# A change to a kernel

A Trainium2 kernel in raw Bass. Each change is traced through the code before it is run; then its result is given, and at the end why.

## The inputs

From the reference program:

~~~python
D_MODEL = 1024
BATCH = 1
SEQ = 512
DEPTH = 1
CTX_LEN = 256
GRID_W = 64
D_MIX = D_MODEL
HEAD_DIM = 64
ATT_HEADS = 8
ATT_KV_HEADS = 2
GQA_GROUP = ATT_HEADS // ATT_KV_HEADS
D_ATT = ATT_HEADS * HEAD_DIM
D_ATT_KV = ATT_KV_HEADS * HEAD_DIM
ATT_SCALE = HEAD_DIM ** -0.5
ROPE_THETA = 10000.0
ROPE_PAIRS = HEAD_DIM // 4
Q_BLOCK = 128
RWKV_HEADS = 8
RWKV_HEAD = 64
D_RWKV = RWKV_HEADS * RWKV_HEAD
D_DECAY_LORA = 64
D_AAA_LORA = 64
D_GATE_LORA = 128
D_RWKV_IN = 3 * D_RWKV + D_DECAY_LORA + D_AAA_LORA + D_GATE_LORA
D_IN = D_ATT + 2 * D_ATT_KV + D_RWKV_IN
ATT_CUTS = (D_ATT, D_ATT + D_ATT_KV, D_ATT + 2 * D_ATT_KV)
RWKV_CUTS = (D_RWKV, 2 * D_RWKV, 3 * D_RWKV, 3 * D_RWKV + D_DECAY_LORA,
             3 * D_RWKV + D_DECAY_LORA + D_AAA_LORA)
N_EXPERTS = 16
CAPACITY_FACTOR = 2
D_EXPERT = D_MODEL
N_MOD = 6
LN_EPS = 1e-5
RMS_EPS = 1e-6
GN_EPS = 64e-5
L2_EPS = 1e-12
ALPHA = (2.0 * DEPTH) ** 0.25
BETA = (8.0 * DEPTH) ** -0.25
DEPTH_2 = 2
N_HEADS_DIL = 6
def setup_inputs(seed=0):
    out = dict(first_inputs(seed))
    for name, value in second_inputs(seed + 1).items():
        if name != "x":
            out[name + "_2"] = value
    return out
def setup_inputs(seed=0):
    import zlib
    import numpy as np
    out = dict(_drawn_inputs(seed))
    spreads = {}
    factors = {'q_gain': 8.0,
     'k_gain': 8.0,
     'decay_up': 8.0,
     'lnx_g': 4.031,
     'lnx_b': 8.0,
     'diff_subln_gain_2': 4.851}
    for name, (base, spread) in spreads.items():
        noise = np.random.default_rng([zlib.crc32(name.encode()), seed]).standard_normal(out[name].shape)
        drawn = base * np.exp(spread * noise) if base else spread * noise
        out[name] = __import__('jax').numpy.asarray(drawn.astype(out[name].dtype))
    for name, factor in factors.items():
        out[name] = (out[name] * factor).astype(out[name].dtype)
    return out
~~~

## The kernel

This version passes the check below. Parts that the changes do not touch are left out, as marked.

~~~python
from contextlib import ExitStack
import math
import numpy as np
import concourse.bass as bass
from concourse import mybir
F32 = mybir.dt.float32
F32R = mybir.dt.float32r
ALU = mybir.AluOpType
ACT = mybir.ActivationFunctionType
AX = mybir.AxisListType
P = 128
D = 1024
KD = D // P
T, TC = 512, 256
NT, NTC = T // P, TC // P
# ... lines 16 to 19 left out
NE, CAP = 16, 64
# ... lines 21 to 78 left out
    def past(self, *key):
        lane, n = self.known.get(key, ("pe", 0))
        assert not self.final or key in self.known, key
        return self.sems[lane], n
class Lane:
    def __init__(self, name, engine, sem, marks):
        self.name, self.engine, self.sem, self.marks = name, engine, sem, marks
        self.wait_ge = engine.wait_ge
        self.n = 0
    def did(self, ins, *key):
        self.n += 1
        if key:
            self.marks.now[key] = (self.name, self.n)
# ... lines 92 to 95 left out
def build(nc, a, out, known, final, upto, debug):
    ctx = ExitStack()
    marks = Marks(known, final)
    with ctx:
# ... lines 100 to 105 left out
        arena = ctx.enter_context(nc.sbuf_tensor("arena", [P, ARENA - RING_WORDS], F32))
        twins = {}
        def parts_of(name, off, words):
            if name not in twins:
                twins[name] = nc.alloc_sbuf_tensor_at(name, [P, words], F32R, offset=arena_at + 4 * off)
            t = twins[name]
            def view(at, *shape):
                assert off <= at and at + int(np.prod(shape)) <= off + words
                return shaped(t[:, at - off:at - off + int(np.prod(shape))], shape)
            return view
        banks = ctx.enter_context(nc.psum_tensor("banks", [P, 8, 512], F32))
# ... lines 117 to 122 left out
        def region(off, *shape):
            n = int(np.prod(shape))
            if off < RING_WORDS:
                assert off + n <= RING_WORDS, (off, shape)
                return shaped(ring[:, off:off + n], shape)
            assert off + n <= ARENA, (off, shape)
            return shaped(arena[:, off - RING_WORDS:off - RING_WORDS + n], shape)
        ring_r = parts_of("ring_r", 0, RING_WORDS)
# ... lines 131 to 151 left out
        past = marks.past
        V, S, TE, G = nc.vector, nc.scalar, nc.tensor, nc.gpsimd
        views = {"final_x": None}
        def program(l_):
# ... lines 156 to 219 left out
            def split(l, name, v, unit, depth):
# ... lines 221 to 226 left out
                    l.did(S.activation(hi, x_, ACT.Copy).then_inc(l.sem, 1), name, "hi", v)
                else:
                    l.wait_ge(*past(name, "hi", v))
                    l.did(V.tensor_tensor(lo, x_, hi, ALU.subtract).then_inc(l.sem, 1), name, "lo", v)
            def three(view, parts, start=True, stop=True):
# ... lines 232 to 234 left out
                return [("m", view, x_, y_, start and i == 0, stop and i == len(ms) - 1) for i, (x_, y_) in enumerate(ms)]
            def products(name, groups, act_extra=None, dve_extra=None, pool_fn=None, units=(), depth=2, fence=True, before=None, presplit=0, begun=None):
# ... lines 237 to 240 left out
                def f_pe(l):
                    for i, g in enumerate(groups):
                        if g is None:
                            continue
                        if i >= 8:
                            l.wait_ge(*past(name, "read", i - 8 if groups[i - 8] else i - 16))
# ... lines 247 to 259 left out
                        for j, m in enumerate(ms):
# ... lines 261 to 273 left out
                        if "behind" in g:
                            g["behind"](l)
                def reader(who):
                    def f(l):
# ... lines 278 to 280 left out
                        for i, g in enumerate(groups):
# ... lines 282 to 291 left out
                                g["read"](l, banks[:, i % 8, :])
                                l.name_last(name, "read", i)
                            if who == "dve" and "then" in g:
                                g["then"](l)
                        extra = act_extra if who == "act" else dve_extra
                        if extra:
# ... lines 298 to 308 stand in the diff
                def read(l, bank):
                    if l is act:
                        l.did(S.activation(dst, view(bank), ACT.Copy).then_inc(l.sem, 1))
                    else:
                        l.did(V.tensor_copy(dst, view(bank)).then_inc(l.sem, 1))
                return read
            def acc(view, pairs):
                n = len(pairs)
                return [("m", view, x, y, i == 0, i == n - 1) for i, (x, y) in enumerate(pairs)]
# ... lines 318 to 330 left out
            def norm_stage(name, src, dst, tiles, need, affine=None, into=None):
# ... lines 332 to 335 left out
                def f_dve(l):
# ... lines 337 to 349 left out
                    for i in range(tiles):
                        l.did(V.tensor_scalar(dst(i), src(i), mv[:, i, 0:1], rs[:, i:i + 1], ALU.subtract, ALU.mult).then_inc(l.sem, 1))
# ... lines 352 to 484 left out
            mods = Mods("mods1", list(enumerate(first_mods)), *front_mod)
# ... lines 486 to 541 left out
            in_mix_r, in_hT_r = parts_of("mix_r", mixT_at, KD * T), parts_of("in_hT_r", w_in_hT, KD * NALL)
            m.at += -m.at % 8
            in_r = parts_of("in_r", m.at, KD * TC + 4096)
# ... lines 545 to 551 left out
            groups, units = [], []
# ... lines 553 to 559 left out
            for c0 in (0, 256, 512):
                u, hi, lo, n = unit(c0, 256)
                for t in range(NTA if c0 == 512 else NT):
                    dst = qkv[:, t, c0:c0 + 256] if t < NT else kvc[:, t - NT, :]
                    groups.append({"loads": [n], "unit": u, "by": "act", "read": copy_out(dst, lambda b: b[:, 0:256]),
                                   "mms": three(lambda b: b[:, 0:256], [
                                       (h_parts(k, t * P, (t + 1) * P), (hi[:, k, :], lo[:, k, :])) for k in range(KD)])})
            groups, whole = groups[8:], groups[:8]
            groups[4]["after"] = [("h", "ctx_lo", 3)]
            for i in range(4):
                groups[i]["after"] = [("h", "read", 1, i)]
            for j in range(NRW):
                u, hi, lo, n = unit(768 + j * P, P)
                for t0, t1, o in ((0, T, 1), (T, NALL, 3)):
# ... lines 574 to 578 left out
                    groups.append({"loads": [n], "unit": u, "by": "act", "read": read,
                                   "mms": three(lambda b, n=t1 - t0: b[:, 0:n], [
                                       ((hi[:, k, :], lo[:, k, :]), h_parts(k, t0, t1)) for k in range(KD)])})
                groups[-1]["then"] = lambda l, j=j: shift(l, j)
# ... lines 583 to 595 left out
            def w_lo(l, u):
                x_, lo, hi, _ = units[u]
                l.wait_ge(*past("w_in", "hi", u))
                l.did(V.tensor_tensor(lo, x_, hi, ALU.subtract).then_inc(l.sem, 1), "w_in", "lo", u)
# ... lines 600 to 679 left out
            def h_dve(l):
# ... lines 681 to 689 left out
                for k in range(KD):
# ... lines 691 to 694 left out
                    l.did(V.tensor_tensor(h_lo[:, k, lat], hT[:, k, lat], h_hi_of(k, 0, T), ALU.subtract).then_inc(l.sem, 1), "h", "lo", k)
# ... lines 696 to 698 left out
                for c in range(4):
# ... lines 700 to 705 left out
                    l.did(V.tensor_tensor(h_lo[:, ks, ctxs], hT[:, ks, ctxs], ctx_hi[:, ks, :], ALU.subtract).then_inc(l.sem, 1), "h", "ctx_lo", c)
# ... lines 707 to 711 left out
            products("w_in", groups, units=units, fence=False, presplit=3)
            pass
            def attention(name, pairs, width, score, val, dst, scale, bufs, bias=None, lam=None, need=(), mid=None, pool_fn=None,
# ... lines 715 to 725 left out
                groups = lambda k: range((2 * n_key[steps[k][1]] + 3) // 4)
# ... lines 727 to 732 left out
                for k in range(N):
                    for g in groups(k):
# ... lines 735 to 742 left out
                def scores(l, k, which=(0, 1)):
# ... lines 744 to 751 left out
                    both = [[(sc_view(u, s, width(units[u][1]))[:, c:c + n], q, kk)
                             for s, pieces in enumerate(score(*units[u])) for q, kk, c, n in pieces]
# ... lines 754 to 764 left out
                            l.did(ins.then_inc(l.sem, 1), name, "S", 2 * k + v)
# ... lines 766 to 771 left out
                def f_pe(l):
                    if not prior:
                        first_scores(l)
                    def unread(k):
                        b, c = tb_of[k, 0]
                        if nset == 1:
                            return
                        if c >= 3:
                            l.wait_ge(*past(name, "T", *by_cnt[c - 3]))
                        elif prior and k == 0:
                            prior["turn"](l)
                        for i in range(3):
                            TE.matmul(banks[:, b, 0:P], ident, ident, start=True, stop=True)
# ... lines 785 to 790 left out
                    def turn(k):
                        unread(k)
# ... lines 793 to 796 left out
                        for g in groups(k):
# ... lines 798 to 800 left out
                            for m, (v, j) in enumerate(tiles(k)[4 * g:4 * g + 4]):
                                ins = TE.transpose(banks[:, b, m * P:(m + 1) * P], sb(2 * k + v)[:, j * P:(j + 1) * P], ident)
                            l.did(ins.then_inc(l.sem, 1), name, "turned", k, g)
                    def values(k):
# ... lines 805 to 809 left out
                        for g in groups(k):
# ... lines 811 to 818 left out
                    for k in range(N + 2):
# ... lines 820 to 835 left out
                        if 2 <= k <= N:
                            unread(k - 1)
# ... lines 838 to 847 left out
                def f_dve(l):
# ... lines 849 to 869 left out
                    if bias is None:
                        for k in range(N + 1):
# ... lines 872 to 876 left out
                            if k < N:
                                for u in (2 * k, 2 * k + 1):
                                    l.wait_ge(*past(name, "S", u))
                                    if u >= NB:
                                        l.wait_ge(*past(name, "turned", (u - NB) // 2, groups((u - NB) // 2)[-1]))
# ... lines 882 to 884 left out
                    for u in range(2 * N + lag):
                        if u < 2 * N:
# ... lines 887 to 889 left out
                            if u >= NB:
                                k = (u - NB) // 2
                                l.wait_ge(*past(name, "turned", k, groups(k)[-1]))
# ... lines 893 to 914 left out
                def f_act(l):
# ... lines 916 to 928 left out
                    def evac(k):
                        for g in groups(k):
# ... lines 931 to 937 left out
                                               banks[:, tb_of[k, g][0], 0:m * P], ACT.Copy).then_inc(l.sem, 1), name, "T", k, g)
# ... lines 939 to 973 left out
            def part_two():
# ... lines 975 to 993 left out
                def qk_dve(l):
# ... lines 995 to 1027 left out
                    for t in range(NT):
# ... lines 1029 to 1038 left out
                        l.did(V.tensor_tensor(t1, r1, r2, ALU.subtract).then_inc(l.sem, 1))
# ... lines 1040 to 1057 left out
                def turn_qk(first_scores):
                    def f_pe(l):
# ... lines 1060 to 1068 left out
                        for p in range(4):
# ... lines 1070 to 1073 left out
                            for t in range(NT):
                                for e, h in enumerate(PAIRED[p]):
# ... lines 1076 to 1135 left out
            def part_three():
# ... lines 1137 to 1347 left out
                def over_act(l, ts, ready, name):
                    l.wait_ge(*ready)
                    l.did(S.activation(sq[:, :, ts], sq[:, :, ts], ACT.Ln).then_inc(l.sem, 1))
                    l.wait_ge(*l.own())
                    l.did(S.activation(sq[:, :, ts], sq[:, :, ts], ACT.Exp, scale=-0.5).then_inc(l.sem, 1), ro, name)
                def kkn_scaled(l, ts, ready):
                    l.wait_ge(*ready)
                    l.did(V.tensor_tensor(kkn[:, :, ts], kkn[:, :, ts], sq[:, :, ts], ALU.mult).then_inc(l.sem, 1), "kkn", ts.start)
# ... lines 1356 to 1431 left out
                D_ = lambda n: base.at + n * D
# ... lines 1433 to 1469 left out
                def mean_dve(l, t):
# ... lines 1471 to 1475 left out
                    l.did(V.tensor_tensor(heads8(ytm[:, t, :]), heads8(ytm[:, t, :]), over8(mu8[:, t, :]), ALU.subtract).then_inc(l.sem, 1),
# ... lines 1477 to 1507 left out
                def step(n):
# ... lines 1509 to 1512 left out
                    def step_pe(l):
                        def own_products(d):
# ... lines 1515 to 1521 left out
                            for j in range(4):
                                for h, hs in enumerate(halves64):
# ... lines 1524 to 1526 left out
                        def gram(q):
# ... lines 1528 to 1537 left out
                            for e in range(2):
                                for h, hs in enumerate(halves64):
# ... lines 1540 to 1616 left out
                        def for_w(k, d):
# ... lines 1618 to 1623 left out
                            for q in range(4 * d, 4 * d + 4):
                                if k:
                                    TE.matmul(banks[:, d, js(q)], RA(k, d)[:, q % 4, 0:P], state[:, d, q % 4, :], start=True, stop=False)
                                for h, hs in enumerate(halves64):
# ... lines 1628 to 1630 left out
                        def for_u(k, d):
# ... lines 1632 to 1636 left out
                            for q in range(4 * d, 4 * d + 4):
                                for h, hs in enumerate(halves64):
# ... lines 1639 to 1641 left out
                        def for_y(k, d):
# ... lines 1643 to 1646 left out
                            for q in range(4 * d, 4 * d + 4):
                                TE.matmul(banks[:, d, js(q)], RA(k, d)[:, q % 4, P:256], state[:, d, q % 4, :], start=True, stop=False)
                                for h, hs in enumerate(halves64):
# ... lines 1650 to 2053 left out
            def part_four():
                D_ = lambda n: base.at + n * D
                x1, g1, b1 = views["ln1"]
                xh_at, gt_at, xin_at, g1_at, hid_at = D_(4), D_(8), D_(12), D_(20), D_(24)
                tmpx = region(D_(15) + 64, 512)
                sm = Stack(hid_at + 3 * D)
                rw, rwm = sm.take(KD, NE), sm.take(KD, NE)
                slots = sm.take(CAP)
                crow = sm.take(NE)
# ... lines 2063 to 2071 left out
                aff = stats[:, 120:184].rearrange("p (t e) -> p t e", e=NE)
                rank = stats[:, 184:248].rearrange("p (t e) -> p t e", e=NE)
# ... lines 2074 to 2077 left out
                xh_r, mix_r = parts_of("xh_r", xh_at, NT * D), parts_of("mix_r", mixT_at, KD * T)
                xh_hi, xh_lo = mix_r(mixT_at, NT, D), xh_r(xh_at, NT, D)
                g1_r, gt_r = parts_of("g1_r", g1_at, NT * NE * CAP), parts_of("gt_r", gt_at, NE // 2 * T)
                G1, GT = g1_r(g1_at, NT, NE * CAP), gt_r(gt_at, NE // 2, T)
                G1_f = G1.bitcast(F32)
                aff_r = parts_of("aff_r", hid_at + 5 * D, 2 * NT * NE)(hid_at + 5 * D, NT, NE // 2, 2, 2)
# ... lines 2084 to 2090 left out
                def out_pe(l):
# ... lines 2092 to 2112 left out
                    def logits(t):
                        l.wait_ge(*past(wt, "xhT", t))
                        o = banks[:, 2, t * NE:(t + 1) * NE]
# ... lines 2116 to 2145 left out
                    for k in range(KD):
                        ins = TE.matmul(banks[0:1, 6, 0:NE], modcol[:, 24 + k, 0:1], rw[:, k, :], start=(k == 0), stop=(k == KD - 1))
# ... lines 2148 to 2153 left out
                    def unread(count):
                        for i in range(count):
                            TE.matmul(banks[:, 3, :], ident, ident.unsqueeze(1).to_broadcast([P, 4, P]), start=True, stop=True)
# ... lines 2157 to 2162 left out
                    unread(1)
# ... lines 2164 to 2166 left out
                    unread(1)
                    turn(3)
                    logits(0)
                    unread(1)
                    unread_half()
                    logits(3)
                    unread(2)
                    l.wait_ge(*past(wt, "aff"))
                    for t in range(NT):
                        ins = TE.transpose(banks[0:NE, 1, t * P:(t + 1) * P], aff[:, t, :], ident)
                    l.did(ins.then_inc(l.sem, 1), wt, "affT")
                    for r in range(CAP // 8):
                        l.wait_ge(*past(wt, "round", r))
                        unread(2)
                    l.wait_ge(*past(wt, "rank_rows"))
                    for t in range(NT):
                        ins = TE.transpose(banks[:, 2, t * NE:(t + 1) * NE], work[0:NE, 0, t * P:(t + 1) * P], ident[0:NE, 0:NE])
                    l.did(ins.then_inc(l.sem, 1), wt, "rank_cols")
                    unread(3)
                def out_act(l):
# ... lines 2187 to 2214 left out
                    l.did(S.activation(crow[0:1, :], banks[0:1, 6, 0:NE], ACT.Copy).then_inc(l.sem, 1), wt, "crow")
# ... lines 2216 to 2229 left out
                def out_pool(l):
# ... lines 2231 to 2233 left out
                    for t in range(NT):
                        l.wait_ge(*past("xh_hi", t))
                        l.did(G.tensor_tensor(xh_lo[:, at_xh[t], :], xh[:, at_xh[t], :], xh_hi[:, t, :], ALU.subtract).then_inc(l.sem, 1), "xh_lo", t)
                def out_dve(l):
# ... lines 2238 to 2246 left out
                    def first_norm(t):
# ... lines 2248 to 2257 left out
                        l.did(V.scalar_tensor_tensor(out=x1[:, t, :], in0=x1[:, t, :], scalar=mv[:, 0, t, 0:1], in1=g1,
                                                     op0=ALU.subtract, op1=ALU.mult).then_inc(l.sem, 1))
# ... lines 2260 to 2267 left out
                        l.did(V.tensor_scalar(xh[:, at_xh[t], :], x1[:, t, :], mv[:, 1, t, 0:1], rs[:, 1, t:t + 1], ALU.subtract, ALU.mult)
# ... lines 2269 to 2287 left out
                    lg = banks[:, 2, 0:64].rearrange("p (t e) -> p t e", e=NE)
                    l.did(V.reduce_max(mx4, lg, axis=AX.X).then_inc(l.sem, 1))
                    l.wait_ge(*l.own())
                    l.did(V.tensor_tensor(aff, lg, mx4.unsqueeze(2).to_broadcast([P, NT, NE]), ALU.subtract).then_inc(l.sem, 1), wt, "shifted")
# ... lines 2292 to 2296 left out
                    l.did(V.tensor_tensor(aff, aff, sm4.unsqueeze(2).to_broadcast([P, NT, NE]), ALU.mult).then_inc(l.sem, 1), wt, "aff")
                    l.wait_ge(*past(wt, "affT"))
                    cur = banks[0:NE, 1, :]
                    for r in range(CAP // 8):
                        top = best[0:NE, 8 * r:8 * r + 8]
                        left = work[0:NE, r % 2, :]
# ... lines 2303 to 2307 left out
                    taken, count = work[0:NE, 0, :], work[0:NE, 1, :]
# ... lines 2309 to 2314 left out
                    l.did(V.tensor_copy(rank, banks[:, 2, 0:64].rearrange("p (t e) -> p t e", e=NE)).then_inc(l.sem, 1))
                    l.wait_ge(*l.own())
                    es = lambda ap: ap.rearrange("p (e c) -> p e c", c=CAP)
                    for h, (e0, n) in enumerate(((0, 4), (4, 4), (8, 8))):
# ... lines 2319 to 2326 left out
                xinT = region(xin_at, 2, KD, NE * CAP // 2)
                hb = Stack(hid_at, hid_at + 5 * D)
# ... lines 2329 to 2331 left out
                ytmp = region(g1_at, D)
                yhi_r, ylo_r = parts_of("yhi_r", g1_at + D, D), parts_of("ylo_r", g1_at + 2 * D, D)
                y_hi, y_lo = yhi_r(g1_at + D, D), ylo_r(g1_at + 2 * D, D)
                PAIRS = NE // 2
# ... lines 2336 to 2345 left out
                slot_at = [i * SLOT for i in range(RING)] + [mixT_at, xh_at, gt_at, xin_at + 4 * D]
# ... lines 2347 to 2351 left out
                slot_user[4] = slot_user[5] = (ex, "gathered", 23)
                for q in range(PAIRS + 1):
                    if q < PAIRS:
                        load_pair("gate", q)
                        load_pair("up", q)
                    if q:
# ... lines 2358 to 2366 stand in the diff
                    def gather(i):
                        k, part = i % 8, i // 8
                        cols, bank = ((slice(0, 256), banks[:, k, 0:256]), (slice(256, 512), banks[:, 4 + k % 4, 0:256]),
                                      (slice(512, 1024), banks[:, last_home[k], :]))[part]
                        if part == 1:
                            l.wait_ge(*past(ex, "xin", i - 4))
                        elif part == 2 and k < 2:
                            l.wait_ge(*past(ex, "GT", k))
# ... lines 2375 to 2387 left out
                    def gates():
# ... lines 2389 to 2391 left out
                        for q in range(PAIRS):
# ... lines 2393 to 2425 left out
                    def turn_hid(q):
                        l.wait_ge(*past(ex, "hid", q))
                        if q == PAIRS - 1:
# ... lines 2429 to 2431 left out
                        else:
                            l.wait_ge(*past(ex, "xin", 16))
                            l.wait_ge(*past(ex, "xin", 17))
                            l.wait_ge(*past(ex, "GT", 3))
# ... lines 2436 to 2444 left out
                    def scatter(q, part):
                        l.wait_ge(*past(ex, "y_lo", q))
                        for i in range(4 * part, 4 * part + 4):
# ... lines 2448 to 2450 left out
                            bank, ts, v = banks[:, 4 + i % 4, :], slice(t * P, (t + 1) * P), slice(hf * 512, (hf + 1) * 512)
                            TE.matmul(bank, GT[:, q, ts], y_hi[:, v], start=True, stop=False)
                            ins = TE.matmul(bank, GT[:, q, ts], y_lo[:, v], start=False, stop=True)
                            l.did(ins.then_inc(l.sem, 1), ex, "scattered", q, i)
                    def residual(i):
                        TE.matmul(banks[:, i, :], ident, x1[:, i // 2, i % 2 * 512:(i % 2 + 1) * 512], start=True, stop=False)
# ... lines 2457 to 2468 stand in the diff
                        scatter_end(q - 1, 1)
                        l.wait_ge(*past(ex, "hidT", q))
                        residual(4)
                        scatter_end(q, 0)
                        scatter_end(q, 1)
                        for i in (2, 3):
# ... lines 2475 to 2481 left out
                        for hf in range(2):
                            l.wait_ge(*past(ex, "ytmp", q, hf))
# ... lines 2484 to 2499 left out
                    for q in range(1, PAIRS + 1):
# ... lines 2501 to 2507 left out
                        elif q < PAIRS:
                            if q == 2:
                                l.wait_ge(*past(ex, "xin", 14))
                                l.wait_ge(*past(ex, "xin", 15))
                                l.wait_ge(*past(ex, "GT", 5))
# ... lines 2513 to 2517 left out
                        if q < PAIRS:
                            turn_hid(q - 1)
                            down(q - 1, (lambda kh: None if kh else turn_hid(PAIRS - 1)) if q == PAIRS - 1 else None)
                        else:
                            l.wait_ge(*past(ex, "read_gate", PAIRS - 1))
                            l.wait_ge(*past(ex, "read_up", PAIRS - 1))
                            l.wait_ge(*past(ex, "added", PAIRS - 3, 7))
                            for i in range(4):
                                residual(i)
                            for hf in range(2):
                                l.wait_ge(*past(ex, "ytmp", PAIRS - 2, hf))
# ... lines 2529 to 2546 left out
                def ex_act(l):
# ... lines 2548 to 2563 left out
                                               ACT.Copy).then_inc(l.sem, 1), ex, "hidT", q)
                    def down(q):
                        if q < PAIRS - 1:
                            turned_copy(q)
                        if q == PAIRS - 2:
                            turned_copy(q + 1)
# ... lines 2570 to 2579 stand in the diff
                            for i in (9, 11, 13, 15):
                                xin_read(l, i)
                        if q < PAIRS:
                            sig(q)
                        if q == 1:
                            xin_read(l, 17)
                        down(q - 1)
                def ex_dve(l):
# ... lines 2588 to 2604 left out
                    def out(q):
                        if q == 0:
                            l.wait_ge(*past(ex, "slots_turned", 7))
                            l.wait_ge(*past(ex, "gate"))
                        if q == PAIRS - 1:
                            l.wait_ge(*l.own())
                        for hf in range(2):
                            v = slice(hf * 512, (hf + 1) * 512)
# ... lines 2613 to 2622 stand in the diff
                            t, v = i // 2, slice(i % 2 * 512, (i % 2 + 1) * 512)
                            l.wait_ge(*past(ex, "scattered", q, i))
                            l.did(V.tensor_tensor(x1[:, t, v], banks[:, 4 + i % 4, :], x1[:, t, v], ALU.add).then_inc(l.sem, 1),
                                  ex, "added", q, i)
                    for i in range(0, 8, 2):
                        xin_read(l, i)
                    l.wait_ge(*past(ex, "aff_hi"))
                    l.did(V.tensor_tensor(aff_r[:, :, :, 1, :], aff_q, aff_r[:, :, :, 0, :], ALU.subtract).then_inc(l.sem, 1), ex, "aff_lo")
                    gated(0)
                    upped(0)
                    def slots_copy(q):
                        l.wait_ge(*past(ex, "slots_turned", q))
                        l.did(V.tensor_copy(GT[:, q, :], banks[:, slots_home[q], :]).then_inc(l.sem, 1), ex, "GT", q)
                    for q in range(1, PAIRS + 1):
                        if 2 <= q < PAIRS:
# ... lines 2638 to 2660 left out
                        elif q < PAIRS:
# ... lines 2662 to 2667 left out
            def part_five():
# ... lines 2669 to 2685 left out
                small("open", [(first_gain, gains[0, 0, :].unsqueeze(0).to_broadcast([P, D])),
                               (grows[0:96, :], gains.rearrange("l n (k p) -> (l n k) p", p=P)),
                               (grows[96:98, 0:64], a["diff_subln_gain_2"]), (grows[96:98, 64:128], a["diff_subln_gain_2"])],
                      when=[("experts", "up", NE // 2 - 1, 1)])
                small("second", [(ones2, a["k_ones2"]), (sbk, a["k_sb"]),
                                 (lamp, a["diff_lambda_2"].rearrange("l a n -> (l a n)").unsqueeze(0).to_broadcast([P, 256]))],
                      when=[("freed", "down", NE // 2 - 1, 1, e) for e in range(2)])
# ... lines 2693 to 2703 left out
                def lam_difference(l):
                    l.wait_ge(*past("lam_exp"))
                    l.did(V.tensor_tensor(lam[:, 4:6], lv[:, :, 1], lv[:, :, 0], ALU.subtract).then_inc(l.sem, 1))
# ... lines 2707 to 2711 left out
                ffn_r = parts_of("ffn_r", ytmp_at, ARENA - ytmp_at)
                mix_r, h_r = parts_of("mix_r", mixT_at, KD * T), parts_of("h_r", hT_at, KD * T)
                ytmp = rest.take(2, D)
# ... lines 2715 to 2731 left out
                def between(name, coef, key, last=False, done=None, ahead=None):
                    ybank = lambda t: banks[:, 2 * t:2 * t + 2, :].rearrange("p a b -> p (a b)")
                    root = 1.0 / math.sqrt(D)
                    def f_act(l):
# ... lines 2736 to 2748 left out
                                                   ACT.Copy).then_inc(l.sem, 1), name, "hi", t, hf)
                        if done:
                            l.did(S.activation(lam[:, 7:8], eps[:, 0:1], ACT.Sqrt).then_inc(l.sem, 1))
                            if ahead:
                                nxt, (w_, lo, hi, n), _ = ahead
                                l.wait_ge(*past(done, "turned"))
                                l.wait_ge(ring_full[n[0] % RING], n[1])
                                l.did(S.activation(hi, w_, ACT.Copy).then_inc(l.sem, 1), nxt, "hi", 0)
# ... lines 2757 to 2777 left out
                    def f_dve(l):
                        def add(t):
# ... lines 2780 to 2782 left out
                            l.did(V.scalar_tensor_tensor(out=ytmp[:, t % 2, :], in0=ybank(t), scalar=ss[:, t:t + 1], in1=grow,
                                                         op0=ALU.mult, op1=ALU.mult).then_inc(l.sem, 1))
                            l.wait_ge(*l.own())
                            l.did(V.tensor_tensor(x[:, t, :], x[:, t, :], ytmp[:, t % 2, :], ALU.add).then_inc(l.sem, 1), name, "x", t)
# ... lines 2787 to 2792 left out
                        def evac(t):
                            for hf in range(2):
                                l.wait_ge(*past(name, "hi", t, hf))
                                ks, ts = slice(4 * hf, 4 * hf + 4), slice(t * P, (t + 1) * P)
                                l.did(V.tensor_tensor(hT_lo[:, ks, ts], four(banks[:, 2 * t + hf, :]), hT_hi[:, ks, ts],
                                                      ALU.subtract).then_inc(l.sem, 1), name, "lo", t)
# ... lines 2799 to 2820 left out
                    def f_pe(l):
                        if last:
                            return
                        for t in range(2 if done else 0, NT):
                            if t == NT - 1:
                                first_half(l, ahead[0], ahead[2], name)
                            turn_x(l, name, t)
                    def f_pool(l):
                        nxt, (w_, lo, hi, n), _ = ahead
                        l.wait_ge(*past(nxt, "hi", 0))
                        l.did(G.tensor_tensor(lo, w_, hi, ALU.subtract).then_inc(l.sem, 1), nxt, "lo", 0)
                    stage(name, fence=done is None, act=f_act, dve=f_dve, pe=f_pe, pool=f_pool if ahead else None)
                def opening(ahead):
                    name, ex, q = "open", "experts", NE // 2 - 1
                    nxt, (w_, w_lo, w_hi, w_n), w_groups = ahead
                    g2, b2 = views["ln2"]
                    bst = stats[:, 0:48].rearrange("p (t b c) -> p t b c", b=2, c=6)
                    mv = stats[:, 80:88].rearrange("p (t b) -> p t b", b=2)
                    sd, rs = stats[:, 100:104], stats[:, 110:114]
                    def f_pe(l):
                        views["end"]()
                        def unread(t, count):
# ... lines 2843 to 2853 stand in the diff
                            l.did(S.activation(rs[:, t:t + 1], sd[:, t:t + 1], ACT.Sqrt).then_inc(l.sem, 1), name, "sd", t)
                        def of_x(t):
                            l.wait_ge(*past(name, "x", t))
                            l.did(S.activation(region(body - D, D), x[:, t, :], ACT.Square, scale=1.0 / math.sqrt(D), accum_out=ss[:, 4 + t:5 + t])
                                  .then_inc(l.sem, 1))
                            l.wait_ge(*l.own())
# ... lines 2860 to 2865 left out
                                                   ACT.Copy).then_inc(l.sem, 1), name, "hi", t, hf)
# ... lines 2867 to 2875 left out
                        l.wait_ge(*past(ex, "scattered", q, 7))
                        l.wait_ge(ring_full[w_n[0] % RING], w_n[1])
                        l.did(S.activation(w_hi, w_, ACT.Copy).then_inc(l.sem, 1), nxt, "hi", 0)
# ... lines 2879 to 2887 left out
                    def f_dve(l):
                        def moments(t):
                            for hf in range(2):
                                l.wait_ge(*past(ex, "scattered", q, 2 * t + hf))
# ... lines 2892 to 2896 left out
                            l.did(V.scalar_tensor_tensor(out=x[:, t, :], in0=banks[:, 2 * t:2 * t + 2, :].rearrange("p a b -> p (a b)"),
                                                         scalar=mv[:, t, 0:1], in1=g2, op0=ALU.subtract, op1=ALU.mult).then_inc(l.sem, 1),
                                  name, "lifted", t)
# ... lines 2900 to 2911 left out
                        def evac(t):
                            for hf in range(2):
                                l.wait_ge(*past(name, "hi", t, hf))
                                ks, ts = slice(4 * hf, 4 * hf + 4), slice(t * P, (t + 1) * P)
                                l.did(V.tensor_tensor(hT_lo[:, ks, ts], four(banks[:, 2 * t + hf, :]), hT_hi[:, ks, ts],
                                                      ALU.subtract).then_inc(l.sem, 1), name, "lo", t)
# ... lines 2918 to 2935 left out
                    def f_pool(l):
                        for e in range(2):
                            l.wait_ge(*past("freed", "down", q, 1, e))
                        for i, coef in enumerate((1.0, 0.5)):
                            l.did(G.memset(eps[:, i:i + 1], NORM_EPS / coef ** 2).then_inc(l.sem, 1), name, "eps")
                        l.wait_ge(*past(nxt, "hi", 0))
                        l.did(G.tensor_tensor(w_lo, w_, w_hi, ALU.subtract).then_inc(l.sem, 1), nxt, "lo", 0)
                    stage(name, fence=False, pe=f_pe, act=f_act, dve=f_dve, pool=f_pool)
                def ffn(l_, f_, early, behind, hooks=None):
# ... lines 2945 to 2947 left out
                    hid_at = free.at
                    hid = free.take(NF, T)
                    hid_r = parts_of("hid_r", hid_at, NF * T)
                    hid_lo = hid_r(hid_at, NF, T)
# ... lines 2952 to 2956 left out
                    gt_at = mixT_at + KD * T
                    two_r, tail_r = parts_of("two_r", gt_at, 2 * D), parts_of("tail_r", t_at[0], 3 * 2048)
# ... lines 2959 to 2963 left out
                    C_, D_, A_, B_ = ((n0 + i) % RING for i in range(4))
# ... lines 2965 to 3003 left out
                    s4 = lambda v: region(gt_at + 1024 * (v % 2), 4, P)
                    def operand(v, name):
# ... lines 3006 to 3013 left out
                        at_ = gt_at + 1024 * e
                        return region(at_, 4, P), parts(at_, 4, P), parts(at_ + 512, 4, P)
                    low, top = slice(0, T // 2), slice(T // 2, T)
                    half_of = lambda k4, ts: (hT_hi[:, 4 * k4:4 * k4 + 4, ts], hT_lo[:, 4 * k4:4 * k4 + 4, ts])
# ... lines 3018 to 3020 left out
                    diff["T1"] = region(hid_at + 20 * T, 4, T // 2)
# ... lines 3022 to 3025 left out
                    b12 = region(hid_at + 18 * T, 2, 4, P)
                    def diff_dve(l, d):
                        l.wait_ge(*past(sx, "B12"))
                        if d == "T3":
                            ins = V.tensor_tensor(by_tile(diff["T3"]), in_bank(1), b12, ALU.subtract)
                        elif d == "T1":
                            l.did(V.tensor_tensor(by_tile(diff["T1"]), b12, by_tile(B11[0]), ALU.subtract).then_inc(l.sem, 1))
                            l.wait_ge(*l.own())
                            ins = V.tensor_tensor(diff["T1"], diff["T1"], B11[1], ALU.subtract)
                        else:
                            l.wait_ge(*past(sx, "T1"))
                            ins = V.tensor_tensor(by_tile(diff["T2"]), in_bank(1), by_tile(diff["T1"]), ALU.subtract)
                        l.did(ins.then_inc(l.sem, 1), sx, d)
                    def last_diff_dve(l):
                        l.wait_ge(*past(sx, "T2"))
                        l.did(V.tensor_tensor(diff["T4"], B21[0], diff["T2"], ALU.subtract).then_inc(l.sem, 1))
# ... lines 3042 to 3047 left out
                        l.did(S.activation(dparts[d][0], diff[d], ACT.Copy).then_inc(l.sem, 1), sx, "hi", d)
                    def diff_lo(l, d):
# ... lines 3050 to 3052 left out
                        l.did(V.tensor_tensor(dparts[d][1], diff[d], dparts[d][0], ALU.subtract).then_inc(l.sem, 1), sx, "lo", d)
# ... lines 3054 to 3058 left out
                    def sum_dve(l, v, name):
# ... lines 3060 to 3066 left out
                        elif name == "S3":
                            l.wait_ge(*past(sx, "S1", v))
                            ins = V.tensor_tensor(raw(v, 1, 0), raw(v, 0, 0), raw(v, 1, 0), ALU.subtract)
                        elif name == "S2":
                            l.wait_ge(*past(sx, "S1", v))
                            ins = V.tensor_tensor(s2, s1, raw(v, 0, 0), ALU.subtract)
                        else:
                            l.wait_ge(*past(sx, "S2", v))
                            ins = V.tensor_tensor(s4(v), raw(v, 0, 1), s2, ALU.subtract)
# ... lines 3076 to 3086 left out
                        l.did(S.activation(hi, x_, ACT.Copy).then_inc(l.sem, 1), sx, "hi", v, name)
                    def lo_dve(l, v, name):
# ... lines 3089 to 3094 left out
                        l.did(V.tensor_tensor(lo, x_, hi, ALU.subtract).then_inc(l.sem, 1), sx, "lo", v, name)
# ... lines 3096 to 3116 left out
                    def then1(l):
                        l.wait_ge(*past(sx, "whole_hi"))
                        l.did(V.tensor_tensor(whole[1], whole[0], whole[2], ALU.subtract).then_inc(l.sem, 1), sx, "whole_lo")
# ... lines 3120 to 3151 left out
                    for u in range(pairs):
# ... lines 3153 to 3156 left out
                        h_his.append(hid_r(hid_at + 6 * T, 2, T) if u == pairs - 1 else parts(gt_at + u % 2 * 2 * T, 2, T))
# ... lines 3158 to 3198 left out
                    tail768 = lambda v: region(hid_at + (2 + 2 * (v // 2)) * T + T // 2, 768)
# ... lines 3200 to 3293 left out
                    def down_pe(l):
                        def tile(u, t):
                            _, w_lo, w_hi, n = w_units[u]
                            for c in range(2):
                                f, ts = 2 * u + c, slice(t * P, (t + 1) * P)
                                for hf in range(2):
                                    ns = slice(hf * 512, (hf + 1) * 512)
                                    h_hi, h_lo = h_his[u][:, c, ts], hid_lo[:, f, ts]
# ... lines 3302 to 3323 left out
                        for t in range(NT):
                            if behind and t == NT - 1:
                                turn_x(l, behind, 0)
                            tile(pairs - 2, t)
                            if behind and t == NT - 1:
                                turn_x(l, behind, 1)
# ... lines 3330 to 3333 left out
                def mixer(l_, early, behind):
# ... lines 3335 to 3350 left out
                    fm = {c * P: i for i, c in enumerate([0, 1, 2, 3, 4, 5, 9, 10, 11, 12, 15, 16, 17, 18, 19, 20])}
# ... lines 3352 to 3359 left out
                    for u, (c0, width) in enumerate(unit_cols):
# ... lines 3361 to 3371 left out
                    for c0 in sorted(list(fm) + list(tm)):
# ... lines 3373 to 3388 left out
                        else:
                            width, v0 = tm[c0]
                            for t in range(NT):
                                ts = slice(t * P, (t + 1) * P)
                                gs.append({"by": halves(len(gs)), "loads": [n], "unit": u,
                                           "read": copy_out(vt[:, t, v0:v0 + width], lambda b, width=width: b[:, 0:width]),
                                           "mms": three(lambda b, width=width: b[:, 0:width],
                                                        [((hT_hi[:, k, ts], hT_lo[:, k, ts]), (hi[:, k, :], lo[:, k, :]))
# ... lines 3397 to 3491 left out
                    gs[28]["behind"] = dil_scores
# ... lines 3493 to 3626 left out
                    def tile(u, t):
                        _, w_lo, w_hi, n = w_units[u]
                        ts = slice(t * P, (t + 1) * P)
                        for k in (2 * u, 2 * u + 1):
                            for hf in range(2):
                                ns = slice(hf * 512, (hf + 1) * 512)
                                bank = banks[:, 2 * t + hf, :]
                                TE.matmul(bank, mix_hi[:, k, ts], w_hi[:, k % 2, ns], start=(k == 0), stop=False)
                                TE.matmul(bank, mix_hi[:, k, ts], w_lo[:, k % 2, ns], start=False, stop=False)
                                ins = TE.matmul(bank, mix_lo[:, k, ts], w_hi[:, k % 2, ns], start=False, stop=(k == KD - 1))
                        return ins
                    stage(nb, fence=False, pe=st_pe, act=st_act, dve=st_dve)
                    def out_pe(l):
# ... lines 3640 to 3651 left out
                        for t in range(NT):
                            if t == NT - 1:
                                turn_x(l, behind, 0)
                            tile(2, t)
                            if t == NT - 1:
                                turn_x(l, behind, 1)
# ... lines 3658 to 3742 left out
~~~

## The check

Each version is built for the chip and then run in the instruction-level simulator with its race detector on. The run must end, and the outputs must be finite and agree with the reference within bounds. A version can fail by a data race, a semaphore race, a deadlock, NaN or inf, wrong values, a read of memory that it has not written, or a refusal by the build. The simulator fills memory that was never written with NaN and refuses most reads of bytes that still belong to an earlier tile.

## Change 1, to the kernel above

~~~diff
--- before.py
+++ after.py
@@ -298,11 +298,11 @@
                             extra(l)
                     return f
                 stage(name, fence=fence, pe=f_pe, act=reader("act"), dve=reader("dve"), pool=pool_fn)
-            def first_half(l, name, groups, behind):
+            def first_half(l, name, groups, behind, at=0):
                 for t in (0, 1):
                     l.wait_ge(*past(behind, "lo", t))
                 l.wait_ge(*past(name, "lo", 0))
-                for i, g in enumerate(groups):
+                for i, g in enumerate(groups, at):
                     for m in g["mms"]:
                         TE.matmul(m[1](banks[:, i, :])[:, 0:T // 2], m[2], m[3][:, 0:T // 2], start=m[4], stop=m[5])
             def copy_out(dst, view=lambda b: b):
@@ -2358,9 +2358,7 @@
                         load_pair("down", q - 1)
                     if q == 4:
                         small("ln2", [(g2, a["ln2_g"].to_broadcast([P, D])), (b2, a["ln2_b"].to_broadcast([P, D]))])
-                y_hi_end = parts_of("yhi_end_r", hid_at, D)(hid_at, D)
-                y_lo_end = parts_of("ylo_end_r", hid_at + 2 * D, D)(hid_at + 2 * D, D)
-                y_of = lambda q: (y_hi_end, y_lo_end) if q == PAIRS - 1 else (y_hi, y_lo)
+                GT_end = region(gt_at, NE // 2, T)
                 last_home = (4, 5, 0, 1, 2, 3, 4, 5)
                 slots_home = (4, 5, 6, 7, 0, 1, 4, 5)
                 def ex_pe(l):
@@ -2457,12 +2455,14 @@
                     def scatter_end(q, i):
                         t, hf = i // 2, i % 2
                         ts, v = slice(t * P, (t + 1) * P), slice(hf * 512, (hf + 1) * 512)
-                        hi, lo = y_of(q)
+                        if q == PAIRS - 1:
+                            l.wait_ge(*past(ex, "ytmp", q, hf))
+                            l.did(TE.matmul(banks[:, i, :], GT_end[:, q, ts], ytmp[:, v], start=False, stop=True).then_inc(l.sem, 1),
+                                  ex, "scattered", q, i)
+                            return
                         l.wait_ge(*past(ex, "y_lo", q))
-                        TE.matmul(banks[:, i, :], GT[:, q, ts], hi[:, v], start=False, stop=False)
-                        ins = TE.matmul(banks[:, i, :], GT[:, q, ts], lo[:, v], start=False, stop=(q == PAIRS - 1))
-                        if q == PAIRS - 1:
-                            l.did(ins.then_inc(l.sem, 1), ex, "scattered", q, i)
+                        TE.matmul(banks[:, i, :], GT[:, q, ts], y_hi[:, v], start=False, stop=False)
+                        TE.matmul(banks[:, i, :], GT[:, q, ts], y_lo[:, v], start=False, stop=False)
                     def end():
                         q = PAIRS - 1
                         scatter_end(q - 1, 0)
@@ -2570,10 +2570,10 @@
                         if q == 0:
                             for i in (19, 21, 23):
                                 xin_read(l, i)
-                        for hf in range(2):
+                        for hf in range(2 if q < PAIRS - 1 else 0):
                             v = slice(hf * 512, (hf + 1) * 512)
                             l.wait_ge(*past(ex, "ytmp", q, hf))
-                            l.did(S.activation(y_of(q)[0][:, v], ytmp[:, v], ACT.Copy).then_inc(l.sem, 1), ex, "y_hi", q, hf)
+                            l.did(S.activation(y_hi[:, v], ytmp[:, v], ACT.Copy).then_inc(l.sem, 1), ex, "y_hi", q, hf)
                     sig(0)
                     for q in range(1, PAIRS + 1):
                         if q == 1:
@@ -2613,10 +2613,12 @@
                             l.wait_ge(*past(ex, "downed", q, hf))
                             l.did(V.scalar_tensor_tensor(out=ytmp[:, v], in0=banks[:, 6 + hf, :], scalar=gate[:, q:q + 1], in1=gt2[:, v],
                                                          op0=ALU.mult, op1=ALU.mult).then_inc(l.sem, 1), ex, "ytmp", q, hf)
+                        if q == PAIRS - 1:
+                            return
                         for hf in range(2):
                             v = slice(hf * 512, (hf + 1) * 512)
                             l.wait_ge(*past(ex, "y_hi", q, hf))
-                            l.did(V.tensor_tensor(y_of(q)[1][:, v], ytmp[:, v], y_of(q)[0][:, v], ALU.subtract).then_inc(l.sem, 1))
+                            l.did(V.tensor_tensor(y_lo[:, v], ytmp[:, v], y_hi[:, v], ALU.subtract).then_inc(l.sem, 1))
                         l.name_last(ex, "y_lo", q)
                     def added(q):
                         for i in range(8):
@@ -2843,11 +2845,13 @@
                             for i in range(count):
                                 TE.matmul(banks[:, 2 * t, :], ident, ident.unsqueeze(1).to_broadcast([P, 4, P]), start=True, stop=True)
                         for t in range(NT):
-                            l.wait_ge(*past(name, "lifted", t))
-                            unread(t, 3 if t == 0 else 4)
-                            if t == NT - 1:
-                                first_half(l, nxt, w_groups, name)
+                            if t < NT - 1:
+                                l.wait_ge(*past(name, "lifted", t))
+                                unread(t, (3, 4, 3)[t])
+                            else:
+                                first_half(l, nxt, w_groups[:1], name)
                             turn_x(l, name, t)
+                        first_half(l, nxt, w_groups[1:], name, 1)
                     def f_act(l):
                         def root(t):
                             l.wait_ge(*past(name, "var", t))
~~~

### Trace

1. The hunks in order.
 - `first_half` gains `at=0`, and the bank index counts from `at`.
 - `yhi_end_r`, `ylo_end_r` and `y_of` go. `GT_end = region(gt_at, NE // 2, T)` comes, an F32 view.
 - `scatter_end` for q = 7 waits on `ytmp` q, hf and issues one F32 matmul. Other q use `y_hi`, `y_lo`.
 - ACT `down` makes no `y_hi` for q = 7.
 - DVE `out(7)` returns after the `ytmp` writes, so key `y_lo` 7 goes.
 - `opening`'s `f_pe` loses the wait on `lifted` 3 and the four fillers into bank 6. The first group's half stays ahead of `turn_x` 3, and the rest follow it.

2. Are the new matmul operands legal? `GT_end[:, q, ts]` is [128, 128] F32, stationary. `ytmp[:, v]` is [128, 512] F32, moving, and the output is one 2 KiB bank. Both operands are in SBUF and of one dtype. `residual` already opens the same banks with F32 `ident` and `x1`, so an F32 member of that accumulation group is no new kind. `region` checks `off + n <= ARENA`: GT is 8·512 = 4096 words from `D_(8)`, ending at `D_(12)` = `xin_at`. The view is legal.

3. Who writes the bytes under `GT_end`? `slots_copy` writes `GT[:, q, :]` on DVE through the twin `gt_r`, at the same `gt_at` and shape (8, 512). Index q = 7 covers words 3584 to 4095 in both. The F32 name reads bytes that the F32R name wrote; 4-byte words are unchanged, and slot indicators are exact in either form. Was their order carried by the removed `y_lo` wait? `y_lo` 7 and `ytmp` 7 are both DVE lane counts. The GT copies serve pairs taken in turn, and the old code's order for q = 7 came from a DVE count only slightly later than `ytmp` 7. Between the two counts stood only `y_lo` subtractions, so no GT write lies between them. The new wait covers the same copies.

4. Is `ytmp` ready and complete for each i? i = 0, 2, 4, 6 have hf = 0, read words 0:512 and wait on `ytmp` 7, 0. i = 1, 3, 5, 7 have hf = 1, read 512:1024 and wait on `ytmp` 7, 1. The writer slices are the same, with `then_inc` on the instruction itself. Each half is covered exactly.

5. Could `out(7)` overwrite `ytmp` under a reader? `out(6)` waits on both `y_hi` 6, and its subtractions run on DVE. `out(7)` begins with `l.wait_ge(*l.own())`, which remains. PE did not read `ytmp` before and reads only q = 7 now, after which no `out` runs. Closed inside this stage.

6. Do banks 6 and 7 stay ordered? `down(7)` leaves its result there, and `out(7)` reads bank 6 + hf to make `ytmp` 7, hf. Writing i = 6 after `ytmp` 7, 0 and i = 7 after `ytmp` 7, 1 follows exactly those reads. Bank 4 has the `hidT` wait before `residual(4)`, and banks 0 to 3 have `read_gate`, `read_up` and `added` 5, 7. Those waits are untouched. The flags are right: `residual` has start=True, q = 6 has start=False, stop=False twice, and q = 7 closes with stop=True.

7. Are values kept? The old sum was GT·hi + GT·lo, with lo = ytmp − hi; the new one is GT·ytmp in F32. The two agree far inside any bound.

8. Does any wait use a vanished key? `past` asserts on a missing key in the final build. Printed uses of `y_lo` and `y_hi` are `scatter(q, part)`, `scatter_end` and `out`. The end path calls `scatter_end`, and q = 7 returns before its `y_lo` wait. `opening` waits on `scattered`, still recorded for q = 7, i = 0..7. The printed code holds no stale key.

9. Does the longer life of `ytmp` collide with later writers? PE now reads `g1_at` until `scattered` 7. Opening is `fence=False`; `moments(0)` starts after `scattered` 0 and 1, and `x` 0 and then ACT's Square into `region(body - D, D)` can run while i = 6 and 7 still read `ytmp`. Does `body - D` reach `D_(20)`..`D_(21)`? The definition of `body` is left out. Opening's x writes go to `x`, `eps` and stats bytes that hold no `ytmp`. The "open" and "second" loads start on PE events before `ytmp` 7 was consumed even in the old code, so they already had to avoid it. ACT's evacuating `hi` writes follow `turned`, which PE issues after `views["end"]()`, and its `nxt` `hi` 0 waits on `scattered` 7. The scratch address remains unprinted, and nothing printed places it on `g1_at`.

10. The opening loop: t = 0, 1, 2 give `unread` counts 3, 4, 3 after `lifted` t. At t = 3 the `lifted` 3 wait is gone. Does `turn_x` 3 then write banks 6, 7 while DVE reads them? `between` calls `turn_x(l, name, t)` with no wait before it, so the wait for x must be inside. `x` 3 is made from the result of `lifted` 3, later than that read. The transpose needs `x` 3, hence banks 6 and 7 have been read. The filler into bank 6 that needed `lifted` itself is removed with its wait.

11. Group banks: `w_groups[:1]` with at = 0 uses bank 0; `w_groups[1:]` with at = 1 uses banks 1 upwards. The mapping equals the old enumeration. Each call repeats the waits on `lo` 0, `lo` 1 and `nxt` `lo` 0. The `lo` of t = 0, 1 means banks 0 to 3 have been evacuated. Can the later groups touch banks 6, 7 just filled by `turn_x` 3? The old order would then have had `turn_x` overwrite those groups' partial sums, so the list cannot reach there. The other caller in `between` keeps at = 0.

12. Is there a cycle? The first half at t = 3 waits on `nxt` `lo` 0, which Pool makes after ACT's `hi` 0, which needs `scattered` 7 and a ring load. PE has already issued `scattered` 7. The same wait stood there before `turn_x` 3, and dropping `lifted` 3 adds no edge. The second call's waits are already met. No loop forms.

13. Weighing: order, banks, keys and flags hold in the printed lines. The riskiest new access is PE's read of `ytmp` for q = 7; `l.wait_ge(*past(ex, "ytmp", q, hf))` closes its producer side. A residual doubt is the unprinted scratch address from step 9. The forecast is a pass.

Verdict before the run: it passes the check (chance of passing: 82 in 100).

### Result

The version read memory that it had not written, or went out of bounds.

~~~text
RuntimeError: Attempt to read data for sbuf tensor arena (id: 7) accessed memory that's potentially conflicting with
  - gt_r_143 (line 110, 
~~~

## Trying a fix

The message, cut after `line 110, `, says that a read through `arena`, id 7, met bytes held by `gt_r_143`. Line 110 is the `nc.alloc_sbuf_tensor_at` call in `parts_of`, which made the twin `gt_r`. `slots_copy` writes `GT[:, q, :]` through that twin. Change 1 adds `GT_end = region(gt_at, NE // 2, T)`, and `region` returns a view of `arena`. For q = 7 `scatter_end` reads `GT_end[:, q, ts]`, words 3584 to 4095 of GT, under a name that did not write them. Step 3 saw the two names and took equal words as enough. The repair can supply an F32 view that stays inside `gt_r`, as `G1_f = G1.bitcast(F32)` does for `g1_r`. Moving the write instead would disturb the F32R products of pairs 0 to 6. `ytmp` is written and read through `arena`, so it needs no mending.

~~~diff
--- before.py
+++ after.py
@@ -2359,5 +2359,5 @@
                     if q == 4:
                         small("ln2", [(g2, a["ln2_g"].to_broadcast([P, D])), (b2, a["ln2_b"].to_broadcast([P, D]))])
-                GT_end = region(gt_at, NE // 2, T)
+                GT_end = GT.bitcast(F32)
                 last_home = (4, 5, 0, 1, 2, 3, 4, 5)
                 slots_home = (4, 5, 6, 7, 0, 1, 4, 5)
~~~

`GT.bitcast(F32)` keeps tensor, offset and shape (8, 512) and changes only the dtype, so the matmul reads bytes through the tensor that wrote them, beside an F32 `ytmp`. It takes no new space and adds no count or wait. The first fault may have hidden a race between PE's longer read of `ytmp` and the unprinted scratch at `body - D`, or one in the opening's shortened waits. Neither shows in printed lines, so a pass is likely. Chance of passing: 82 in 100.

The patched version passed the check.

The run confirms that the refused read was the one through `GT_end`. The patched version was not run on a chip. The patch only quiets the check: address, words and waits stay as they were, and no part of the change is given up. The try's "would disturb the F32R products of pairs 0 to 6" holds for moving all the GT writes; the write for q = 7 alone covers none of their words. The opening's reordering was never tested alone.

## Why change 1 failed

The deciding rule is that in this simulator most reads of SBUF, this matmul's among them, must go through the tensor that last wrote the bytes. It is inferred from the message, from the stated check and from the run that passed. Before the change `scatter_end` used `GT[:, q, ts]` for q = 7 too, so writer and reader shared one tensor. On a chip only addresses exist: with the writes still ordered by `ytmp`, the failing version would read the same bytes. Only the checker objects.

The trace in hindsight. Step 3 stopped short at "The F32 name reads bytes that the F32R name wrote; 4-byte words are unchanged". That sentence is true and names the right pair, but the step then tested only bits and order. Its "Between the two counts stood only `y_lo` subtractions" also misses the `ytmp` 7, 1 write, which comes after `ytmp` 7, 0; that is no GT write, so the order it concludes still holds. Step 2's "The view is legal" holds for bounds and dtype only.

Step 13 named PE's read of `ytmp` as the riskiest new access; the access to doubt was `GT_end`. Step 11 is sound, though indirect: the bound on `w_groups` was inferred from the old order, where a shared bank would have been overwritten by `turn_x` 3, and was not counted. The patched version keeps that reordering and passes. Step 9's doubt about the scratch at `body - D` is likewise present in the patched version and raised no report there.

To carry over. When a change reads aliased SBUF through a new view, check that the view derives from the same tensor that last wrote those bytes; equal address, shape and bits do not satisfy this simulator, while a `bitcast` of the writing tensor did.
